# A change to a kernel

A Trainium2 kernel in raw Bass. Each change is traced through the code before it is run; then its result is given, and at the end why.

## The inputs

From the reference program:

~~~python
D_MODEL = 1024
BATCH = 1
SEQ = 256
DEPTH = 1
PLE_DIM = 256
DIFF_HEADS = 4
DIFF_HEAD_DIM = 64
DIFF_WIDTH = DIFF_HEADS * 2 * DIFF_HEAD_DIM
MOBA_HEADS = 8
MOBA_HEAD_DIM = 64
MOBA_WIDTH = MOBA_HEADS * MOBA_HEAD_DIM
MOBA_BLOCK = 256
MOBA_TOPK = 3
ROT_DIM = 16
ROPE_THETA = 500000.0
Q_CHUNK = 128
N_BRANCHES = 2
IN_COLS = 4 * DIFF_WIDTH + 4 * MOBA_WIDTH + N_BRANCHES * D_MODEL
EPS = 1e-6
SUBLN_EPS = 1e-5
D_MIX = D_MODEL
HEAD_DIM = 64
NSA_HEADS = 8
NSA_KV_HEADS = 2
NSA_WIDTH = NSA_HEADS * HEAD_DIM
KV_W = NSA_KV_HEADS * HEAD_DIM
CONV_GROUPS = 8
CONV_WIDTH = D_MIX - NSA_WIDTH
CONV_K = 3
CMP_BLK = 32
CMP_STRIDE = 16
SEL_BLK = 64
SEL_TOPN = 8
WINDOW = 512
Q_BLK = 64
FORCE_SCORE = 1e4
REL_BUCKETS = 32
REL_MAX_DIST = 128
PEER_HEADS = 8
PEER_NKEYS = 128
PEER_EXPERTS = PEER_NKEYS * PEER_NKEYS
PEER_QDIM = 128
PEER_TOPK = 16
PEER_CHUNK = 128
IN_COLS_2 = sum(IN_SIZES)
SPLIT_POINTS = tuple(int(v) for v in np.cumsum(IN_SIZES)[:-1])
def setup_inputs(seed=0):
    out = dict(first_inputs(seed))
    for name, value in second_inputs(seed + 1).items():
        if name != "x":
            out[name + "_2"] = value
    return out
def setup_inputs(seed=0):
    import zlib
    import numpy as np
    out = dict(_drawn_inputs(seed))
    spreads = {}
    factors = {'norm_g': 4.678,
     'lambda_k1': 6.171,
     'lambda_q2': 6.301,
     'lambda_k2': 2.765,
     'subln_g': 8.0,
     'ln_ffn_g_2': 4.019,
     'cmp_pe_k_2': 8.0,
     'cmp_pe_v_2': 3.416,
     'norm_attn_g_2': 4.507,
     'norm_conv_g_2': 4.831}
    for name, (base, spread) in spreads.items():
        noise = np.random.default_rng([zlib.crc32(name.encode()), seed]).standard_normal(out[name].shape)
        drawn = base * np.exp(spread * noise) if base else spread * noise
        out[name] = __import__('jax').numpy.asarray(drawn.astype(out[name].dtype))
    for name, factor in factors.items():
        out[name] = (out[name] * factor).astype(out[name].dtype)
    return out
~~~

## The kernel

This version passes the check below. Parts that the changes do not touch are left out, as marked.

~~~python
from contextlib import ExitStack
import numpy as np
import concourse.bass as bass
from concourse import mybir
F32 = mybir.dt.float32
F32R = mybir.dt.float32r
BF16 = mybir.dt.bfloat16
U32 = mybir.dt.uint32
ALU = mybir.AluOpType
ACT = mybir.ActivationFunctionType
AX = mybir.AxisListType.X
P = 128
T = 256
TT = T // P
D = 1024
KC = D // P
DH = 64
# ... lines 18 to 34 left out
RING = 4
HSLOT = D // 2
# ... lines 37 to 45 left out
def plan():
# ... lines 47 to 101 left out
    for s in steps:
        k = {"proj": SLOTS_OF.get(s[-1], 1), "ple": 2, "merge": 8, "out1": 8, "gate": 8,
             "cmpk": 1, "cmpv": 1, "out2": 8, "wq": 8}.get(s[0], 0)
# ... lines 105 to 107 left out
NSLOT = len(SLOTS)
SLOT_AT = {}
for _n, (_s, _i) in enumerate(SLOTS):
    SLOT_AT.setdefault(_s, _n)
# ... lines 112 to 118 stand in the diff
QUADS = T // 4
COPY_LAG = 4
GRP = 16
# ... lines 122 to 138 left out
def block_program(nc, x_t, p_t, params, consts, weights, c_rows, mods, w2k, w2v, pe, keys, u_t, v_rows, final_rows,
                  bias_one, c_dram, bias_dram, g_dram, out_t):
    with ExitStack() as ctx:
        def sb(name, shape, dt=F32):
            return ctx.enter_context(nc.sbuf_tensor(name, shape, dt))
        def sem(name):
            return ctx.enter_context(nc.semaphore(name))
        psum = ctx.enter_context(nc.psum_tensor("psum", [P, 8, 512], F32))
# ... lines 147 to 155 left out
        ident = sb("ident", [P, P])
        iota = sb("iota", [P, P])
        ones = sb("ones", [P, P])
# ... lines 159 to 161 left out
        std = sb("std", [P, T])
        rstd = sb("rstd", [P, T])
        small = sb("small", [P, 64])
# ... lines 165 to 171 left out
        eps_c = sb("eps_c", [P, 3])
        def pcol(name, a=0, n=1):
            return par[:, PAR[name][0] + a:PAR[name][0] + a + n]
        def blk(a, n=1):
            return arena[:, a, :] if n == 1 else arena[:, a:a + n, :]
# ... lines 177 to 179 left out
        SC, PT, EX, SQ, MERGED, PLE, PTOK, TAB, MSK, REL = 72, 78, 88, 94, 102, 110, 118, 120, 122, 124
# ... lines 181 to 207 left out
        junk = s_sb[:, 0:D]
        c_act = s_sb[:, 2560:2560 + D]
        late_junk, late_c_act = s_sb[:, 2816:2816 + D], flat(124, 4)
        def sc_of(p):
            return flat(SC + 3 * (p % 2), 3).rearrange("p (m c) -> p m c", m=2)
        def ex_of(p):
            return flat(EX + 3 * (p % 2), 3).rearrange("p (m c) -> p m c", m=2)
        def pt_of(p):
# ... lines 216 to 221 stand in the diff
            return s_sb[:, n * i:n * i + n].rearrange("p (m h k) -> p m h k", m=2, h=HEADS)
        def cmp_of(k):
            return flat(P - 16 + 8 * k, 8).rearrange("p (h k a) -> p h k a", h=HEADS, k=TOPK)
# ... lines 225 to 229 left out
        sel_1, sel_2 = psum[:, 4, 0:T], psum[:, 4, T:2 * T]
        sel_w = [psum[:, 5, T * x:T * x + T] for x in range(2)]
# ... lines 232 to 259 left out
        small_in = sem("small_in")
# ... lines 261 to 264 left out
        const_set = sem("const_set")
# ... lines 266 to 270 left out
        a_done = sem("a_done")
        a_read = sem("a_read")
        v_done = sem("v_done")
        v_read = sem("v_read")
# ... lines 275 to 284 left out
        t_ready = sem("t_ready")
        th_done = sem("th_done")
        part_hi = sem("part_hi")
        part_lo = sem("part_lo")
# ... lines 289 to 297 stand in the diff
        rstd_ready = sem("rstd_ready")
        h_ready = sem("h_ready")
        cos_done = sem("cos_done")
# ... lines 301 to 360 left out
        row_rstd = sem("row_rstd")
        out_ready = sem("out_ready")
        stored = sem("stored")
# ... lines 364 to 372 stand in the diff
            elif k == "proj":
                a_order += [s]
                if s[1] in FIRST1:
                    v_order += [("rope", s[1])]
            elif k in ("pv", "gates"):
                a_order += [s]
            elif k == "subln":
                a_order += [s + (j,) for j in range(2)]
            elif k in ("ple", "gate", "wq"):
                a_order += [s + (j,) for j in range(KC)]
            elif k in ("cmpk", "cmpv"):
                a_order += [s + (0,)]
# ... lines 385 to 392 left out
        AT = {s: n for n, s in enumerate(a_order)}
        rope_blocks = [n for n in FIRST1 if n[1] in "qk" and n[0] in "dm"]
        VT = {s: n for n, s in enumerate(v_order)}
        NA, NVB = len(a_order), len(v_order)
        NORM_BASE = {0: 0, 2: 8, 3: 16}
        def filled(*s):
            return AT[s] + 1
# ... lines 400 to 474 left out
        def _(sp):
# ... lines 476 to 490 left out
            for name, dst in (("ident", ident[:, :]), ("iota", iota[:, :]), ("valid", valid[:, :]),
                              ("cos", cos_t), ("sin", sin_t), ("mask", mask), ("perm", perm)):
                sp.dma_start(dst, consts[:, CST[name][0]:CST[name][1]]).then_inc(small_in, 16)
            sp.dma_start(rel_c[0:33, :], consts[0:33, CST["rev"][0]:CST["rev"][1]]).then_inc(small_in, 16)
# ... lines 495 to 507 left out
            def load_tile(src, base, s, n, waits):
                for who, value in waits:
                    sp.wait_ge(who, value)
                sp.dma_start(ring[:, (base + s) % RING, :], src[n]).then_inc(slot_in[(base + s) % RING], 16)
# ... lines 512 to 544 left out
        def _(pe_):
# ... lines 546 to 549 left out
            def take_a(n):
                nonlocal filled_a
                filled_a = n
                if n >= 2:
                    pe_.wait_ge(a_read, n - 1)
                return abuf(n)
            def take_v(n):
                if n >= 4:
                    pe_.wait_ge(v_read, n - 3)
                return vbuf(n)
            def mm(out, lhs, rhs, start, stop, **kw):
                return nc.tensor.matmul(out, lhs, rhs, start=start, stop=stop, **kw)
            filled_a = 0
            def fill_wait(count):
                if not count:
                    return
                n = filled_a + 1
                pe_.wait_ge(const_set, 1)
                pe_.wait_ge(small_in, 16 * 8)
                pe_.wait_ge(a_read, n - 1)
                for _ in range(count):
                    mm(psum[:, n % 2, 0:P], ones[:, :], ident[:, :], True, True)
            def sum_squares(n, sq, chunks, ready):
                out = take_a(n)
                for c in range(chunks):
# ... lines 575 to 594 stand in the diff
                for c in range(chunks):
                    ready(c)
                    last = mm(out, w[:, width + c * P:width + c * P + P], rhs[:, c, :], c == 0, c == chunks - 1)
                last.then_inc(done, 1)
            def split_mms(out, half, at, rhs, first, last):
                w1, w0 = w_hi[:, half, at:at + P], w_lo[:, half, at:at + P]
                mm(out, w1, rhs[0], first, False)
                mm(out, w1, rhs[1], False, False)
                return mm(out, w0, rhs[0], False, last)
# ... lines 604 to 632 left out
            def rope_turn(b):
                pe_.wait_ge(small_in, 16 * 8)
                pe_.wait_ge(a_read, filled("proj", rope_blocks[b]))
                out = take_v(VT[("rope", rope_blocks[b])])
                mm(out, perm, blk(RAW + b), True, True).then_inc(v_done, 1)
            pending = []
            for s in STEPS:
                kind = s[0]
                fill_wait(FILLERS.get(s, 0))
# ... lines 642 to 647 stand in the diff
                    k = s[1]
# ... lines 649 to 664 stand in the diff
                    jobs, width, cols = ROWS[s[1]]
                    k0, slots = SPLIT[SLOT_AT[s]], SLOTS_OF.get(s[1], 1)
                    take, at, done = (take_v, VT, v_done) if jobs == 4 else (take_a, AT, a_done)
# ... lines 668 to 670 left out
                    for x in range(2 * slots):
                        half = half_ready(k0 + x // 2, x % 2)
                        for j in range(jobs):
                            i, col = (j // 2, (j % 2) * T) if jobs == 4 else (j, 0)
# ... lines 675 to 686 left out
                elif kind == "proj":
                    base = 0 if s[1] in FIRST1 + FILL1 else 8
                    if s[1] in ("dq0", "nq0"):
                        split_pair(AT[s], SPLIT[SLOT_AT[s]], lambda c, base=base: pe_.wait_ge(h_ready, base + c + 1))
                    elif s[1] not in ("dq1", "nq1"):
                        split_projection(AT[s], SPLIT[SLOT_AT[s]], lambda c, base=base: pe_.wait_ge(h_ready, base + c + 1))
# ... lines 693 to 696 left out
                elif kind == "gates":
                    pe_.wait_ge(a_read, filled("proj", "gt"))
# ... lines 699 to 701 left out
                    last.then_inc(a_done, 1)
                elif kind == "scores":
# ... lines 704 to 706 left out
                    if p < 8:
                        pe_.wait_ge(rope_done, 16)
                        pe_.wait_ge(v_read, VT[("proj", "mv", 3)] + 1)
# ... lines 710 to 712 left out
                    else:
                        pe_.wait_ge(a_read, filled("proj", "kw"))
                        pe_.wait_ge(v_read, VT["out1", KC - 1] + 1)
                        q, k = blk(NQ + (p - 8) // 2), blk(KS if p % 2 == 0 else KW)
                    if p >= 2:
                        pe_.wait_ge(masked_done, p - 1)
                    out = scb(p)
                    for m in range(2):
                        r = slice(DH * m, DH * m + DH)
                        mm(out[:, m, 0:P], q[r, 0:P], k[r, 0:P], True, True)
                        last = mm(out[:, m, P:TRI], q[r, P:T], k[r, :], True, True)
                    last.then_inc(scores_done, 1)
                elif kind == "turn":
                    p = s[1]
                    pe_.wait_ge(probs_done, p + 1)
                    if p:
                        pe_.wait_ge(pt_done, p if p < 10 else p + 1)
                    if p == 9:
# ... lines 731 to 736 stand in the diff
                                                       ex_of(p)[:, m, c * P:c * P + P], ident[:, :])
                    last.then_inc(turn_done, 1)
                elif kind == "pv":
                    p = s[1]
                    pe_.wait_ge(pt_done, p + 1 if p < 8 else p + 2)
                    if p < 8:
                        pe_.wait_ge(v_read, VT[("proj", "dv" if p < 4 else "mv", 3)] + 1)
                    out = take_a(AT[s])
                    pt = pt_of(p)
                    if p < 4:
                        v = flat(DV, 4).rearrange("p (i n) -> p i n", i=TT)
                        mm(out, v[:, 0, P * p:P * p + P], pt[:, 0, 0:T], True, False)
# ... lines 749 to 755 left out
                    else:
                        pe_.wait_ge(a_read, filled("proj", "nv", TT - 1))
# ... lines 758 to 765 left out
                    last.then_inc(a_done, 1)
                elif kind == "subln":
                    for j in range(2):
                        pe_.wait_ge(osq_done, 2 * j + 2)
                        take_a(AT[s + (j,)])
                        mm(psum[:, AT[s + (j,)] % 2, :], ones[:, :], flat(SQ + 2 * j, 2), True, True).then_inc(a_done, 1)
# ... lines 772 to 797 left out
                elif kind in ("cmpk", "cmpv"):
                    which = 0 if kind == "cmpk" else 1
                    w1 = slot_ready(SLOT_AT[s])
                    pe_.wait_ge(a_read, filled("proj", ("kc", "vc")[which]))
# ... lines 802 to 807 left out
                    last.then_inc(a_done, 1)
                elif kind in ("cmpk1", "cmpv1"):
                    s = (kind[:4],)
                    which = 0 if kind == "cmpk1" else 1
                    pe_.wait_ge(a_read, filled(*s, 0))
                    out = take_a(AT[s + (1,)])
                    if which == 0:
                        for g in range(2):
                            last = mm(out[DH * g:DH * g + DH, 0:CMP_PAD], w2s[:, 0, :], h1[:, 0, g, :], True, True)
                    else:
                        for r in range(4):
                            for g in range(2):
                                last = mm(out[32 * r:32 * r + 32, DH * g:DH * g + DH], h1[:, 1, g, :], w2s[:, 1, :],
                                          True, True)
                    last.then_inc(a_done, 1)
                elif kind == "cmps":
# ... lines 824 to 830 stand in the diff
                                at = (i * 4 + r) * CMP_PAD
                                last = mm(psum[:, 6 + g, at:at + CMP_PAD], blk(NQ + r)[DH * g:DH * g + DH, P * i:P * i + P],
                                          kct[DH * g:DH * g + DH, :], True, True)
                    last.then_inc(cmp_step, 1)
                elif kind == "cmpt":
                    pe_.wait_ge(cmp_vec, 8)
                    pe_.wait_ge(pt_done, 10)
                    for g in range(2):
                        for i in range(TT):
                            last = nc.tensor.transpose(turned[:, g, P * i:P * i + P], csc[:, i, g, :], ident[:, :])
                    last.then_inc(cmp_step, 1)
                elif kind == "mix":
                    counts = ((6, 8, 10, 11), (5, 7, 9, 12))[s[1]]
                    sum_squares(AT[s], blk(SQ + 4 * s[1], 4), 4, lambda c, n=counts: pe_.wait_ge(osq_done, n[c]))
                    if s[1]:
                        split_pair(VT["out2", 0], first_wq - KC, part_ready("out2"), take_v, v_done, (0,))
                elif kind == "wq":
                    split_pair(AT["wq", 0], first_wq, lambda c: pe_.wait_ge(h_ready, 16 + c + 1))
# ... lines 849 to 851 left out
                elif kind == "route":
                    pe_.wait_ge(peer_in, 16)
                    pe_.wait_ge(v_read, NVB)
                    for x in range(4):
# ... lines 856 to 858 left out
                        for m in range(2):
                            for j in range(4):
                                hd = first + j
                                pe_.wait_ge(a_read, filled("wq", hd))
# ... lines 863 to 975 left out
        def _(act):
            def empty(n, dst, func=ACT.Copy, cols=None, **kw):
                act.wait_ge(a_done, n + 1)
                src = abuf(n) if cols is None else abuf(n)[:, 0:cols]
                nc.scalar.activation(dst, src, func, **kw).then_inc(a_read, 1)
# ... lines 981 to 992 left out
            def high(half, src):
                nc.scalar.activation(w_hi[:, half, :], src, ACT.Copy).then_inc(hi_done, 1)
# ... lines 995 to 1012 left out
            def high_parts(kind, chunks):
                for c in chunks:
                    src, made, free = part_of(kind, c)
                    act.wait_ge(*made)
                    act.wait_ge(*free)
                    nc.scalar.activation(h_hi[:, c, :], src, ACT.Copy).then_inc(part_hi, 1)
            def norm_square(k, c):
                if k:
                    act.wait_ge(*{2: (x_ready, c + 1), 3: (v_read, VT[("out2", c)] + 1)}[k])
                if k == 2 and c == 0:
                    act.wait_ge(sub_done, 12)
                if k and c == 0:
                    act.wait_ge(a_done, filled(*{2: ("subln", 1), 3: ("mix", 1)}[k]))
# ... lines 1026 to 1033 left out
            act.wait_ge(const_set, 2)
            nc.scalar.activation(small[:, 58:60], eps_c[:, 0:2], ACT.Sqrt)
            for s in STEPS:
# ... lines 1037 to 1041 left out
                if kind in WIDE:
                    for j in range(KC):
# ... lines 1044 to 1048 left out
                        if kind == "gate":
                            act.wait_ge(v_read, VT[("merge", 2 * j + 1)] + 1)
# ... lines 1051 to 1055 left out
                if kind == "lam":
                    act.wait_ge(lam_step, 2)
                    nc.scalar.activation(small[:, 2:4], small[:, 0:2], ACT.Exp).then_inc(cact_ready, 1)
# ... lines 1059 to 1061 left out
                elif kind == "norm":
                    k = s[1]
                    for c in {0: range(KC), 2: (), 3: (KC - 1,)}[k]:
                        if k == 0:
                            act.wait_ge(x_in[c // 4], 16)
                        norm_square(k, c)
# ... lines 1068 to 1082 stand in the diff
                    if k:
                        second = (first_2 if k == 2 else first_wq) + 1
                        high_slot(second, 1, SLOT_OF_SPLIT[second])
# ... lines 1086 to 1088 left out
                    for c in range(KC):
                        act.wait_ge(t_ready, first + c + 1)
                        if c == 0 and k:
                            act.wait_ge(*((a_done, filled("gate", 7)) if k == 2 else (v_done, VT["out2", 7] + 1)))
                        t = blk(NTMP[k] + c)
                        if k:
                            sh = (0 if k == 2 else 24) + c
                            nc.scalar.activation(h_hi[:, c, :], t, ACT.Identity, bias=mod[:, sh:sh + 1]).then_inc(th_done, 1)
                        else:
                            nc.scalar.activation(h_hi[:, c, :], t, ACT.Copy).then_inc(th_done, 1)
                elif s == ("x1", 0):
                    act.wait_ge(x1_ssq, 1)
                    act.wait_ge(x_ready, KC)
                    nc.scalar.activation(blk(PLE), psum[:, 7, 0:T], ACT.Sqrt, scale=1.0 / D, bias=eps_c[:, 0:1])\
                        .then_inc(x1_std, 1)
                elif kind == "proj" and s[1] in ("dv", "mv"):
                    pass
                elif kind == "gates":
                    act.wait_ge(a_done, AT[s] + 1)
                    nc.scalar.activation(gsig[:, :, :], abuf(AT[s]).rearrange("p (i n) -> p i n", i=TT)[:, :, 0:24],
                                         ACT.Sigmoid).then_inc(a_read, 1)
                elif kind == "proj" and s[1] == "nv":
                    for j in range(TT):
                        empty(AT[s + (j,)], blk(NV + j))
                    nc.scalar.activation(small[:, 58:60], eps_c[:, 0:2], ACT.Sigmoid)
                elif kind == "proj" and s[1] in ("kc", "vc"):
                    act.wait_ge(a_done, AT[s] + 1)
                    win = win_of(0 if s[1] == "kc" else 1)
                    for g in range(2):
                        src = abuf(AT[s])[DH * g:DH * g + DH, :]
# ... lines 1119 to 1125 left out
                elif kind == "soft":
# ... lines 1127 to 1130 left out
                    for m in range(2):
                        for i in range(TT):
                            cols = slice(0, P) if i == 0 else slice(P, TRI)
                            n = 2 * m + i
                            nc.scalar.activation(ex_of(p)[:, m, cols], sc_of(p)[:, m, cols], ACT.Exp,
                                                 bias=nmax[:, p % 2, n:n + 1], accum_out=sums[:, p % 2, n:n + 1])\
# ... lines 1137 to 1139 left out
                elif kind == "turn":
                    p = s[1]
                    act.wait_ge(turn_done, p + 1)
                    if p >= 3:
                        act.wait_ge(a_done, filled("pv", p - 3) if p < 11 else filled("pv", (p - 3) | 1))
# ... lines 1145 to 1150 left out
                elif kind == "pv":
                    p = s[1]
                    if p == 9:
                        act.wait_ge(mod_done, MODS_B)
# ... lines 1155 to 1161 stand in the diff
                        act.wait_ge(x1_ssq, 1)
                        square(blk(OT + 4 + (p - 9) // 2), blk(SQ + 4 + (p - 9) // 2), osq_done)
                elif kind == "subln":
                    for j in range(2):
                        n = AT[s + (j,)]
                        act.wait_ge(a_done, n + 1)
                        nc.scalar.activation(flat(SQ + 2 * j, 2), psum[:, n % 2, :], ACT.Sqrt, scale=1.0 / P,
                                             bias=eps_c[:, 1:2]).then_inc(a_read, 1)
# ... lines 1170 to 1173 left out
                elif kind in ("cmpk", "cmpv"):
                    which = 0 if kind == "cmpk" else 1
                    n = AT[s + (0,)]
                    act.wait_ge(a_done, n + 1)
# ... lines 1178 to 1181 left out
                    nc.scalar.activation(h1[:, which, :, 0:CMP_N], hid[:, 0:2, :], ACT.Gelu_apprx_tanh,
                                         bias=pebias[:, which:which + 1]).then_inc(a_read, 1)
                elif kind in ("cmpk1", "cmpv1"):
# ... lines 1185 to 1187 left out
                    else:
                        n = AT[s + (1,)]
                        act.wait_ge(a_done, n + 1)
# ... lines 1191 to 1198 left out
                elif kind == "conv" and s[1]:
                    b = s[1] - 1
                    act.wait_ge(conv_done, b + 1)
                    square(blk(OT + b), blk(SQ + b), osq_done)
# ... lines 1203 to 1205 left out
                elif kind == "mix":
                    if s[1] == 0:
                        act.wait_ge(a_done, filled("gates"))
                        act.wait_ge(conv_done, 4)
# ... lines 1210 to 1216 stand in the diff
                elif kind == "route":
                    for n in range(2):
                        high_u(n, n, True)
                    for x in range(4):
                        i, first = x // 2, 4 * (x % 2)
                        act.wait_ge(key_done, x + 1)
                        banks = psum[:, 2 + 2 * (x % 2):4 + 2 * (x % 2), :]
# ... lines 1224 to 1245 left out
            def third_weights(s, q):
                act.wait_ge(hot2_ready, q + 1)
                for t in range(4):
                    col = sel_w2[:, 4 * q + t:4 * q + t + 1] if isinstance(q, int) else sel_w2[:, bass.ds(q * 4 + t, 1)]
# ... lines 1250 to 1255 left out
            def copy_quad(s, q, more):
# ... lines 1257 to 1260 left out
                nc.scalar.activation(dst, late_of(psum[:, GBANKS[s], :]), ACT.Copy).then_inc(g_read, 1)
# ... lines 1262 to 1334 left out
            def row_root(i):
                act.wait_ge(row_ssq, i + 1)
                nc.scalar.activation(small[:, 22 + i:23 + i], small[:, 20 + i:21 + i], ACT.Sqrt, scale=1.0 / D,
                                     bias=eps_c[:, 0:1]).then_inc(row_std, 1)
# ... lines 1339 to 1345 left out
        def _(pool):
# ... lines 1347 to 1358 left out
            for s in STEPS:
# ... lines 1360 to 1365 left out
                while k_lo <= ahead(s):
                    src = ring[:, SLOT_OF_SPLIT[k_lo] % RING, HSLOT:D]
                    low(k_lo, (2 * k_lo + 1) % 4, src, 2 * k_lo + 2, lo1_done)
                    k_lo += 1
                if kind in WIDE:
                    for j in range(KC):
                        while k_lo <= ahead_in(s, j):
                            src = ring[:, SLOT_OF_SPLIT[k_lo] % RING, HSLOT:D]
# ... lines 1374 to 1396 left out
                elif kind == "proj" and s[1] in rope_blocks:
                    b = rope_blocks.index(s[1])
                    pool.wait_ge(small_in, 16 * 8)
                    pool.wait_ge(a_read, filled(*s))
# ... lines 1401 to 1432 left out
                elif kind == "conv":
                    for b in s[1:]:
                        pool.wait_ge(a_read, filled("proj", f"ch{b}"))
                        nc.gpsimd.tensor_tensor(blk(CONV + 4 + b), blk(CONV + 4 + b), blk(CONV + 8 + b), ALU.mult)\
                            .then_inc(z_done, 1)
                    for b in s[1:]:
                        pool.wait_ge(conv_step, 3 * b + 3)
                        pool.wait_ge(a_read, filled("proj", f"cb{b}"))
# ... lines 1441 to 1447 left out
            def low_tile(s, n):
                src, k = ring[:, (NSLOT + s) % RING, :], NSPLIT + s
# ... lines 1450 to 1460 left out
            pool.dma_start(late_c_act, c_dram.to_broadcast([P, D])).then_inc(cact_in, 16)
# ... lines 1462 to 1479 left out
        @block.vector
        def _(dve):
# ... lines 1482 to 1487 stand in the diff
                dve.wait_ge(rstd_ready, ready)
            def low(half, src, hi_value):
                dve.wait_ge(hi_done, hi_value)
                v.tensor_tensor(w_lo[:, half, :], src, w_hi[:, half, :].bitcast(F32), ALU.subtract)\
                    .then_inc(lo0_done, 1)
            def modulation(m):
                src, b = mod_at(m)
# ... lines 1495 to 1504 left out
            def rope(b):
# ... lines 1506 to 1508 left out
                v.tensor_tensor(tmp, vbuf(n), sin_t, ALU.mult).then_inc(v_read, 1)
                dve.wait_ge(v_read, n + 1)
                dve.wait_ge(cos_done, b + 1)
                v.tensor_tensor(blk(QK + b), blk(QK + b), tmp, ALU.add).then_inc(rope_done, 1)
            v.memset(ones[:, :], 1.0).then_inc(const_set, 1)
            v.memset(eps_c[:, 0:1], EPS)
            v.memset(eps_c[:, 2:3], EPS * EPS)
            v.memset(eps_c[:, 1:2], SUBLN_EPS).then_inc(const_set, 1)
# ... lines 1517 to 1526 left out
            def weigh_square(c):
                dve.wait_ge(squared, NORM_BASE[2] + c + 1)
                dve.wait_ge(gain_step, 2)
                if c:
                    dve.wait_ge(squares_summed, c)
                    v.scalar_tensor_tensor(gain_sum, blk(SQ + c), gain_sq[:, c:c + 1], gain_sum, ALU.mult, ALU.add)\
                        .then_inc(squares_summed, 1)
                else:
                    v.tensor_scalar(gain_sum, blk(SQ), gain_sq[:, 0:1], None, ALU.mult).then_inc(squares_summed, 1)
            k_lo, ropes = 0, []
            for s in STEPS:
# ... lines 1538 to 1544 left out
                if kind == "small":
                    dve.wait_ge(rel_done, 1)
                    v.tensor_copy(bias_rows, psum[0:HEADS, 6, 0:TRI]).then_inc(rel_read, 1)
                elif kind == "lam":
                    for j in range(2):
                        a, b = pcol("lam", 128 * j, 64), pcol("lam", 128 * j + 64, 64)
                        v.tensor_tensor_reduce(s_sb[:, 2048 + 64 * j:2112 + 64 * j], a, b, 1.0, 0.0, ALU.mult, ALU.add,
                                               small[:, j:j + 1]).then_inc(lam_step, 1)
                    dve.wait_ge(cact_ready, 2)
                    v.tensor_tensor(small[:, 4:5], small[:, 3:4], small[:, 2:3], ALU.subtract).then_inc(lam_step, 1)
                    dve.wait_ge(lam_step, 3)
                    v.tensor_scalar(small[:, 5:6], small[:, 4:5], -LAM_INIT, None, ALU.add).then_inc(lam_step, 1)
                    v.tensor_scalar(small[:, 6:7], pcol("subln_g"), 1.0 - LAM_INIT, None, ALU.mult).then_inc(lam_step, 1)
                    fg = pcol("final_g", 0, KC)
                    v.tensor_tensor(gain_sq, fg, fg, ALU.mult).then_inc(gain_step, 1)
                    dve.wait_ge(gain_step, 1)
                    v.tensor_scalar(gain_sq, gain_sq, EPS, None, ALU.add).then_inc(gain_step, 1)
                elif kind == "norm":
# ... lines 1563 to 1570 left out
                        dve.wait_ge(mod_ready, 3)
                        dve.wait_ge(o_ready, 12)
                    if k == 2:
# ... lines 1574 to 1584 stand in the diff
                        if c < KC:
# ... lines 1586 to 1592 stand in the diff
                            t, hi, lo = blk(NTMP[k] + c - 1), h_hi[:, c - 1, :].bitcast(F32), h_lo[:, c - 1, :]
                            if k:
                                sh = (0 if k == 2 else 24) + c - 1
# ... lines 1596 to 1601 left out
                elif s == ("x1", 0):
                    dve.wait_ge(x1_std, 1)
                    v.reciprocal(blk(PLE + 1), blk(PLE)).then_inc(x1_rstd, 1)
# ... lines 1605 to 1613 left out
                elif kind == "proj" and s[1] in ("dv", "mv"):
# ... lines 1615 to 1618 left out
                    for j in range(4):
                        n = VT[s + (j,)]
                        dve.wait_ge(v_done, n + 1)
                        v.tensor_copy(rows[:, j // 2, (j % 2) * T:(j % 2) * T + T], vbuf(n)).then_inc(v_read, 1)
# ... lines 1623 to 1626 left out
                elif kind == "scores":
# ... lines 1628 to 1637 left out
                    else:
# ... lines 1639 to 1641 left out
                        bias = sheet[:, j:j + 5:4, :]
# ... lines 1643 to 1649 left out
                elif kind == "soft":
# ... lines 1651 to 1655 left out
                    v.reciprocal(rs, sums[:, p % 2, :]).then_inc(inv_done, 1)
                    dve.wait_ge(inv_done, p + 1)
                    if p < 4:
                        e = ex_of(p)
                        v.tensor_scalar(rs[:, 2:4], rs[:, 2:4], small[:, 5:6], None, ALU.mult).then_inc(lam_scaled, 1)
# ... lines 1661 to 1671 left out
                    elif p >= 8:
                        j, br = (p - 8) // 2, 1 + p % 2
                        g = gsig[:, :, :].rearrange("p i (h b) -> p h i b", b=3)[:, j:j + 5:4, :, br]
                        dve.wait_ge(a_read, filled("gates"))
# ... lines 1676 to 1691 left out
                elif kind == "merge":
                    for nb in range(KC):
# ... lines 1694 to 1698 left out
                        v.tensor_tensor(m_, vbuf(na), sa, ALU.mult).then_inc(v_read, 1)
                        dve.wait_ge(gates_ready, 3)
                        dve.wait_ge(v_done, nb_ + 1)
                        v.tensor_tensor(sb_, vbuf(nb_), sb_, ALU.mult).then_inc(v_read, 1)
                        dve.wait_ge(v_read, nb_ + 1)
                        v.tensor_tensor(m_, m_, sb_, ALU.add).then_inc(merged_ready, 1)
                elif kind == "out1":
                    for nb in range(KC):
# ... lines 1707 to 1709 left out
                        v.tensor_tensor(xres[:, nb, :], vbuf(n), xres[:, nb, :], ALU.add).then_inc(v_read, 1)
                elif kind == "gate":
# ... lines 1712 to 1717 left out
                    for nb in range(KC):
# ... lines 1719 to 1723 left out
                        dve.wait_ge(a_read, filled(*s, nb))
                        v.tensor_tensor(blk(PLE + nb), blk(PLE + nb), blk(SIG + nb), ALU.mult).then_inc(ple_step, 1)
                        dve.wait_ge(ple_step, nb + 1)
                        v.tensor_tensor(blk(MERGED + nb), xres[:, nb, :], blk(PLE + nb), ALU.add).then_inc(x_ready, 1)
                elif kind == "cmpk":
                    v.memset(flat(CBIAS, 2), NEG).then_inc(const_set, 1)
                    dve.wait_ge(const_set, 3)
# ... lines 1731 to 1733 left out
                elif kind == "cmps":
                    dve.wait_ge(cmp_step, 1)
                    dve.wait_ge(cmp_vec, 1)
                    for g in range(2):
                        src = psum[:, 6 + g, 0:T].rearrange("p (i c) -> p i c", i=TT)
# ... lines 1739 to 1750 left out
                    v.reciprocal(cst1[:, 2, :], cst1[:, 1, :]).then_inc(cmp_vec, 1)
                    dve.wait_ge(cmp_vec, 6)
                    for i in range(TT):
                        g = gsig[:, i, :].rearrange("p (h b) -> p h b", b=3)[:, :, 0]
                        dve.wait_ge(a_read, filled("gates"))
# ... lines 1756 to 1772 left out
                            .then_inc(conv_step, 1)
                elif kind == "mix":
                    j = s[1]
# ... lines 1776 to 1782 stand in the diff
                        v.scalar_tensor_tensor(o, o, g, rstd[:, :], ALU.mult, ALU.mult).then_inc(o_ready, 1)
                    if j:
                        low_parts("out2", range(4, KC))
                elif kind == "out2":
                    dve.wait_ge(mod_done, 24)
                    for nb in range(KC):
                        lows(ahead_in(s, nb))
                        if nb >= 3:
                            dve.wait_ge(squared, NORM_BASE[3] + nb - 1)
                            if nb > 3:
                                dve.wait_ge(squares_summed, 3 + nb)
                            v.tensor_tensor(blk(SQ), blk(SQ), blk(SQ + nb - 2), ALU.add).then_inc(squares_summed, 1)
# ... lines 1795 to 1798 left out
                        v.scalar_tensor_tensor(xres[:, nb, :], vbuf(n), mod[:, 16 + nb:17 + nb], xres[:, nb, :],
                                               ALU.mult, ALU.add).then_inc(v_read, 1)
# ... lines 1801 to 2034 left out
    at = np.cumsum([0, 512, 128, 128, 128, 128, 128, 128, 24, 512, 512, 512])
# ... lines 2036 to 2070 left out
        elif k in ("cmpk", "cmpv"):
# ... lines 2072 to 2077 left out
def kernel(**inputs):
# ... lines 2079 to 2082 left out
    def col(v):
# ... lines 2084 to 2125 left out
~~~

## The check

Each version is built for the chip and then run in the instruction-level simulator with its race detector on. The run must end, and the outputs must be finite and agree with the reference within bounds. A version can fail by a data race, a semaphore race, a deadlock, NaN or inf, wrong values, a read of memory that it has not written, or a refusal by the build. The simulator fills memory that was never written with NaN and refuses most reads of bytes that still belong to an earlier tile. The race detector takes semaphore waits and drains, with what follows from them, as order. Queue order serves between TensorE's matmuls and transposes, except in the row-tile case below; on another engine it does not order a compute instruction's write after an earlier compute instruction's read, whatever the distance. It also counts as data races, when nothing orders them, two engines on one PSUM bank and 32-partition quadrant, reads included; two matmuls from different row tiles of one tiling mode into one bank and quadrant; and two Pool instructions in which different Q7 cores both read or both write the same 16 partitions, the cores being counted from each operand's start partition. A wait on an engine's compute instruction covers its earlier compute instructions. Most reads of SBUF or PSUM bytes last written under another tensor's name are refused, padding included.

## Change 1, to the kernel above

~~~diff
--- before.py
+++ after.py
@@ -112,7 +112,7 @@
 SPLIT = {_n: _k for _k, _n in enumerate(n for n, (s, _) in enumerate(SLOTS) if s[0] not in ("ple", "cmpk", "cmpv"))}
 NSPLIT = len(SPLIT)
 SLOT_OF_SPLIT = {_k: _n for _n, _k in SPLIT.items()}
-FILLERS = {("turn", 4): 4, ("turn", 8): 4, ("wq",): 15}
+FILLERS = {("turn", 4): 4, ("turn", 8): 4, ("wq",): 9}
 POOL_TILES = 48
 MODS_A, MODS_B, MODS_C = 21, 33, 40
 LAST_MODS = [54 + 8 * i for i in range(8)]
@@ -216,6 +216,9 @@
             return flat(PT + 3 * (p % 3), 3).rearrange("p (m c) -> p m c", m=2)
         bias_rows = flat(SC, 2)[0:HEADS, 0:TRI]
         gain_sum = blk(OT)
+        root_at = {0: 48, 2: 50, 3: 52}
+        token_sum = psum[:, 6:8, T:T + 1]
+        token_row = psum[:, 6, 0:T]
         gain_sq, gain_both = small[:, 32:40], small[:, 40:48]
         def scores_of(i):
             n = 2 * HEADS * NKEYS
@@ -289,9 +292,12 @@
         x1_ready = sem("x1_ready")
         squared = sem("squared")
         squares_summed = sem("squares_summed")
-        both_ssq = sem("both_ssq")
+        token_ssq = sem("token_ssq")
+        token_std = sem("token_std")
+        token_inv = sem("token_inv")
+        token_diag = sem("token_diag")
+        token_rows = sem("token_rows")
         x1_ssq = sem("x1_ssq")
-        both_std = sem("both_std")
         x1_std = sem("x1_std")
         x1_rstd = sem("x1_rstd")
         gain_step = sem("gain_step")
@@ -364,9 +370,7 @@
         a_order, v_order = [], []
         for s in STEPS:
             k = s[0]
-            if k == "norm":
-                a_order += [s + ("ssq",)] if s[1] != 2 else []
-            elif k == "proj" and s[1] in ("dv", "mv"):
+            if k == "proj" and s[1] in ("dv", "mv"):
                 v_order += [s + (j,) for j in range(4)]
             elif k == "proj" and s[1] in ROWS:
                 a_order += [s + (j,) for j in range(TT)]
@@ -575,20 +579,24 @@
                     ready(c)
                     last = mm(out, ones[:, :], sq[:, c, :], c == 0, c == chunks - 1)
                 last.then_inc(a_done, 1)
-            def summed_squares(k):
+            def token_squares(k):
                 if k == 2:
                     pe_.wait_ge(pt_done, 8)
                     pe_.wait_ge(gain_step, 2)
-                    out = psum[:, 6, 0:T]
-                else:
-                    out = take_a(AT[("norm", 3, "ssq")])
-                pe_.wait_ge(squares_summed, 6 if k == 2 else 11)
-                mm(out, ones[:, :], gain_sum if k == 2 else blk(SQ), True, False)
-                for c in (6, 7):
-                    pe_.wait_ge(squared, NORM_BASE[k] + c + 1)
-                    lhs = gain_sq[:, c:c + 1].to_broadcast([P, P]) if k == 2 else ones[:, :]
-                    last = mm(out, lhs, blk(SQ + c), False, c == 7)
-                last.then_inc(both_ssq if k == 2 else a_done, 1)
+                if k:
+                    pe_.wait_ge(squares_summed, 6 if k == 2 else 11)
+                terms = {0: range(KC), 2: (None, 6, 7), 3: (None, 6, 7)}[k]
+                for c in terms:
+                    if c is not None:
+                        pe_.wait_ge(squared, NORM_BASE[k] + c + 1)
+                    sq = blk(SQ + c) if c is not None else gain_sum if k == 2 else blk(SQ)
+                    col = gain_sq[:, c:c + 1] if k == 2 and c is not None else ones[:, 0:1]
+                    for i in range(TT):
+                        last = mm(psum[:, 6 + i, T:T + 1], sq[:, P * i:P * i + P], col, c == terms[0], c == terms[-1])
+                last.then_inc(token_ssq, 1)
+            def token_spread(k):
+                pe_.wait_ge(token_diag, {0: 1, 2: 2, 3: 3}[k])
+                mm(token_row, ones[:, :], std[:, :], True, True).then_inc(token_rows, 1)
             def projection(n, slot, chunks, width, rhs, ready, take, done):
                 w = slot_ready(slot)
                 out = take(n)
@@ -642,6 +650,7 @@
                 if kind == "small":
                     pe_.wait_ge(small_in, 16 * 8)
                     pe_.wait_ge(par_in, 16)
+                    pe_.wait_ge(t_ready, KC)
                     rel = par[0:33, PAR["rel"][0]:PAR["rel"][1]]
                     mm(psum[0:HEADS, 6, 0:TRI], rel, rel_c[0:33, 0:TRI], True, True).then_inc(rel_done, 1)
                 elif kind == "norm":
@@ -649,16 +658,23 @@
                     pe_.wait_ge(const_set, 1)
                     if k == 0:
                         for _ in range(10):
-                            mm(psum[:, 7, 0:P], ones[:, :], ones[:, :], True, True)
-                        sum_squares(AT[s + ("ssq",)], blk(SQ, 8), KC, lambda c: pe_.wait_ge(squared, c + 1))
-                        for _ in range(14):
-                            mm(psum[:, 7, 0:P], ones[:, :], ones[:, :], True, True)
-                    else:
-                        summed_squares(k)
-                    if k == 2:
+                            mm(psum[:, 5, 0:P], ones[:, :], ones[:, :], True, True)
+                    token_squares(k)
+                    if k == 0:
+                        for _ in range(4):
+                            mm(psum[:, 5, 0:P], ones[:, :], ones[:, :], True, True)
+                        token_spread(k)
+                        for _ in range(10):
+                            mm(psum[:, 5, 0:P], ones[:, :], ones[:, :], True, True)
+                    elif k == 2:
                         for c in range(KC):
+                            if c == 2:
+                                token_spread(k)
                             last = mm(psum[:, 7, 0:T], ones[:, :], blk(SQ + c), c == 0, c == KC - 1)
                         last.then_inc(x1_ssq, 1)
+                    else:
+                        fill_wait(4)
+                        token_spread(k)
                 elif kind == "proj" and s[1] in ROWS:
                     while pending:
                         rope_turn(pending.pop(0))
@@ -731,6 +747,8 @@
                         pe_.wait_ge(cmp_vec, 2)
                     if p == 0:
                         pe_.wait_ge(rel_read, 1)
+                    if p == 8:
+                        pe_.wait_ge(t_ready, 2 * KC)
                     for m in range(1 if p < 4 else 2):
                         for c in range(3):
                             last = nc.tensor.transpose(turned[:, m, c * P:c * P + P],
@@ -824,7 +842,6 @@
                     pe_.wait_ge(a_read, filled("cmpk", 1))
                     pe_.wait_ge(pt_done, 9)
                     pe_.wait_ge(x1_std, 1)
-                    pe_.wait_ge(both_std, 1)
                     for g in range(2):
                         for i in range(TT):
                             for r in range(4):
@@ -1068,15 +1085,12 @@
                     if k == 0:
                         highs(0)
                         high_slot(1, 0, 1)
-                    if k:
-                        act.wait_ge(rstd_ready, {2: 1, 3: 4}[k])
                     if k == 2:
                         nc.scalar.activation(small[:, 56:58], eps_c[:, 0:2], ACT.Sqrt)
-                        act.wait_ge(both_ssq, 1)
-                        nc.scalar.activation(std[:, :], psum[:, 6, 0:T], ACT.Sqrt, scale=1.0 / D, bias=eps_c[:, 2:3])\
-                            .then_inc(both_std, 1)
-                    else:
-                        empty(AT[s + ("ssq",)], std[:, :], ACT.Sqrt, scale=1.0 / D, bias=eps_c[:, 0:1])
+                    act.wait_ge(token_ssq, {0: 1, 2: 2, 3: 3}[k])
+                    at, e = root_at[k], 2 if k == 2 else 0
+                    nc.scalar.activation(small[:, at:at + 2].unsqueeze(2), token_sum, ACT.Sqrt, scale=1.0 / D,
+                                         bias=eps_c[:, e:e + 1]).then_inc(token_std, 1)
                     if k == 0:
                         high_slot(1, 1, 1)
                         k_hi = 2
@@ -1155,7 +1169,7 @@
                     empty(AT[s], blk(OT + (p if p < 8 else 4 + (p - 9) // 2)))
                     if p < 4:
                         act.wait_ge(a_read, filled("pv", p))
-                        act.wait_ge(a_done, filled("norm", 0, "ssq"))
+                        act.wait_ge(token_ssq, 1)
                         square(blk(OT + p), blk(SQ + p), osq_done)
                     if p > 8:
                         act.wait_ge(a_read, filled("pv", p))
@@ -1210,7 +1224,7 @@
                         square(blk(OT + 3), blk(SQ + 3), osq_done)
                     else:
                         high_parts("out2", range(4))
-                    act.wait_ge(rstd_ready, 2 + s[1])
+                    act.wait_ge(*((rstd_ready, 1) if s[1] else (token_rows, 2)))
                     empty(AT[s], std[:, :], ACT.Sqrt, scale=1.0 / 512, bias=eps_c[:, 0:1])
                     if s[1]:
                         high_parts("out2", range(4, KC))
@@ -1482,6 +1496,17 @@
             v = nc.vector
             def bc(ap, shape):
                 return ap.to_broadcast(shape)
+            def token_inverse(k):
+                n, at = {0: 1, 2: 2, 3: 3}[k], root_at[k]
+                dve.wait_ge(const_set, 1)
+                dve.wait_ge(small_in, 16 * 8)
+                dve.wait_ge(token_std, n)
+                v.reciprocal(small[:, at:at + 2], small[:, at:at + 2]).then_inc(token_inv, 1)
+                dve.wait_ge(token_inv, n)
+                for i in range(TT):
+                    last = v.tensor_scalar(std[:, P * i:P * i + P], ident[:, :], small[:, at + i:at + i + 1], None, ALU.mult)
+                last.then_inc(token_diag, 1)
+                dve.wait_ge(token_rows, n)
             def inverse(std_value, ready):
                 dve.wait_ge(a_read, std_value)
                 v.reciprocal(rstd[:, :], std[:, :]).then_inc(rstd_ready, 1)
@@ -1574,11 +1599,9 @@
                         dve.wait_ge(h_ready, 8)
                         dve.wait_ge(x_ready, 8)
                         dve.wait_ge(a_done, filled("gate", KC - 1))
-                        dve.wait_ge(both_std, 1)
-                        v.reciprocal(rstd[:, :], std[:, :]).then_inc(rstd_ready, 1)
-                        dve.wait_ge(rstd_ready, 2)
+                        token_inverse(k)
                     else:
-                        inverse(filled(*s, "ssq"), {0: 1, 3: 5}[k])
+                        token_inverse(k)
                         lows(ahead(s))
                     first = {0: 0, 2: 8, 3: 16}[k]
                     for c in range(KC + 1):
@@ -1586,7 +1609,7 @@
                             t = blk(NTMP[k] + c)
                             gain = {0: pcol("norm_g", c), 2: gain_both[:, c:c + 1], 3: gm[:, 1, c:c + 1]}[k]
                             src = blk(MERGED + c) if k == 2 else xres[:, c, :]
-                            v.scalar_tensor_tensor(t, src, gain, rstd[:, :], ALU.mult, ALU.mult)\
+                            v.scalar_tensor_tensor(t, src, gain, token_row, ALU.mult, ALU.mult)\
                                 .then_inc(t_ready, 1)
                         if c:
                             dve.wait_ge(th_done, first + c)
@@ -1776,7 +1799,7 @@
                     if j:
                         low_parts("out2", range(4))
                         dve.wait_ge(o_ready, 8)
-                    inverse(filled(*s), 3 + j)
+                    inverse(filled(*s), 1 + j)
                     for c in range(4):
                         g = pcol(("conv_g", "attn_g")[j], c)
                         o = blk(OT + 4 * j + c)
~~~

### Trace

1. The hunks in order.
   - FILLERS: `("wq",): 15` becomes 9.
   - New names: `root_at` (columns 48 to 53 of `small`), `token_sum = psum[:, 6:8, T:T + 1]`, and `token_row = psum[:, 6, 0:T]`.
   - Semaphores: `both_ssq` and `both_std` go. `token_ssq`, `token_std`, `token_inv`, `token_diag` and `token_rows` come.
   - `a_order` loses the norm entries.
   - PE: `summed_squares` becomes `token_squares` and `token_spread`.
   - PE "small" gains a wait on `t_ready`. The PE norm step is rewritten, with its k = 0 fillers in bank 5.
   - PE turn 8 gains `t_ready, 2 * KC`. "cmps" loses `both_std`.
   - ACT: the norm root now reads `token_sum` into `small`. The pv wait becomes `token_ssq, 1`. The mix wait changes.
   - DVE: `token_inverse` is added, the norm scale reads `token_row`, and the `rstd_ready` counts are renumbered.

2. Arithmetic and shapes of `token_squares`. The statement `mm(psum[:, 6 + i, T:T + 1], sq[:, P * i:P * i + P], col, ...)` has a 128x128 stationary operand and a 128x1 moving operand. It gives 128 tokens by 1. For k = 0, eight chunks go to bank 6 (i = 0) and bank 7 (i = 1), with start at c = 0 and stop at c = 7. Does interleaving two open groups clear bits? The two groups lie in different banks, and the Trainium skill's PSUM page limits a `first_mm` clear to one bank, so each sum survives. For k = 2 the terms are None, 6, 7. The first uses the weighted `gain_sum` with ones, and the later ones use `gain_sq[:, c:c + 1]`, which are the same three products as before.

3. The spread. DVE forms `std` as `ident` times the reciprocal, per block i of 128 columns, so column 128i + t holds only 1/root of token t, on partition t. `mm(token_row, ones, std)` sums down the partitions, and every partition receives the row. It replaces `rstd` correctly. For k = 2 the eps is column 2 of `eps_c`, as before.

4. Semaphore counts. `token_ssq`, `token_std`, `token_inv`, `token_diag` and `token_rows` each rise once per norm, to 1, 2 and 3. The waits use {0: 1, 2: 2, 3: 3}. `token_diag` rises on the last of the two `tensor_scalar` instructions, and a wait on an engine's compute instruction covers its earlier compute instructions. `rstd_ready` is now raised only by the two mixes: `inverse(filled(*s), 1 + j)` waits for 1 and then 2, and ACT's mix 1 waits for 1. These agree.

5. Does `std` get overwritten while in use? In mix 0 ACT writes `std` after `token_rows, 2`, so PE has finished reading the k = 2 diagonal. In mix 1 ACT waits for `rstd_ready, 1`, so the mix 0 reciprocal is done. For k = 3 DVE writes `std` after its own mix 1 reciprocal, for which `dve.wait_ge(rstd_ready, ready)` stood. From k = 0 to k = 2, DVE itself waited for `token_rows, 1`. These close.

6. Bank 6 and bank 7 at k = 0. ACT reads `token_sum`, banks 6 and 7, after `token_ssq, 1`. PE next issues four fillers to `psum[:, 5, 0:P]`, a different bank. `token_spread` then writes bank 6 after `token_diag, 1`, which follows `token_std, 1`, hence ACT's read. The ten fillers after it are again in bank 5, while DVE reads bank 6. No clash. The later bank 6 matmul in "small" waits for `t_ready, KC`, so DVE's reads of `token_row` are over. Where "small" stands in STEPS is in left-out lines.

7. Bank 7 at k = 2. PE runs `token_squares(2)`, whose last matmul does `last.then_inc(token_ssq, 1)`. It then enters:
   `for c in range(KC): if c == 2: token_spread(k)` and
   `last = mm(psum[:, 7, 0:T], ones[:, :], blk(SQ + c), c == 0, c == KC - 1)`.
   Trip c = 0 writes bank 7, columns 0 to 255, with no wait before it. Trip c = 1 does the same. Only at c = 2 does `pe_.wait_ge(token_diag, 2)` stand.
   Meanwhile ACT does `act.wait_ge(token_ssq, 2)` and reads `token_sum`, that is, column 256 of banks 6 and 7.

8. Is there an order between that read and trips 0 and 1? The read is ordered after `token_squares`. Trips 0 and 1 are behind the same matmul in PE's queue and wait on nothing that ACT raises. The first chain from ACT back to PE is `token_std`, then `token_inv` and `token_diag`, met only at c = 2. The columns differ (0 to 255 against 256), but all sit in one 2 KiB bank and both accesses span all four quadrants. The Trainium skill's PSUM page states that a TensorE write and a ScalarE read on one bank and quadrant collide even at disjoint columns, and the check counts that as a data race. The suspicion holds. The `first_mm` clear at c = 0 touches only bits, so the sum's data is not the trouble.

9. Could an earlier wait close it? ACT's preceding instruction in this step is the dummy `Sqrt` on `small[:, 56:58]`, which signals nothing. The hunk prints the PE lines from the end of `token_squares` through c = 1 without a gap, so no unseen wait stands between them.

10. The rest at k = 2 and 3. DVE reads `token_row` in bank 6 while trips 2 to 7 write bank 7, which are separate banks. Turn 8 waits for `t_ready, 2 * KC`, so DVE has left bank 6. ACT's x1 root reads bank 7 after `x1_ssq`, and "cmps" waits for `x1_std`. At k = 3 `fill_wait(4)` targets bank `n % 2`, 0 or 1, clear of 6 and 7.

11. Weighing. The counts, the arithmetic and the reuse of `std` hold. One fault stands on every schedule: at norm 2 the matmuls c = 0 and c = 1 into bank 7 are unordered with ACT's read of `token_sum` in bank 7. The forecast is a data race reported as a PSUM bank conflict.

Verdict before the run: it fails with a data race (chance of passing: 5 in 100).

### Result

The version failed with a data race.

~~~text
PsumBankConflict: PSUM bank conflict (core 0): Activation READ(psum) and the earlier PE WRITE(psum) both use PSUM bank 7, partitions 0-31, and nothing orders them: the earlier instruction is PE instruction #1908 and engine Activation is only synchronized with PE instructions through #1906.
Prior Instruction I-3591 :  PE Matmult out=[dt.float32@psum_set+3584:[[4096, 128], [1, 256]]] in=[dt.float32@arena_set+24320:[[32768, 128], [1, 256]], dt.float32@ones_set:[[128, 128], [1, 128]]] start_tensor_calc=False stop_tensor_calc=False tile_size=(128, 128) tile_position=(0, 0) 
Current Instruction I-7853 : ACT Activation wait:S[token_ssq]>=2 out=[dt.float32@small_set+50:[[64, 128], [1, 2]]] in=[dt.float32@psum_set+3328:[[4096, 128], [512, 2]], dt.float32@eps_c_set+2:[[3, 128], [1, 1]], 0.0009765625, 0] func=ActivationFunctionType.Sqrt  update:S[token_std]++1
~~~

## Trying a fix

Steps 7 and 8 found this fault. PE is known through #1906, the end of `token_squares(2)`; #1908 is trip c = 1, since 24320 / 256 = 95 = `SQ` + 1. It writes bank 7 at 3584, unordered with ACT's `token_sum` read from 3328. Trip c = 0 needs a preceding wait on `token_std`.

~~~diff
--- before.py
+++ after.py
@@ -668,4 +668,5 @@
                             mm(psum[:, 5, 0:P], ones[:, :], ones[:, :], True, True)
                     elif k == 2:
+                        pe_.wait_ge(token_std, 2)
                         for c in range(KC):
                             if c == 2:
~~~

`token_std` reaches 2 only when ACT has finished reading banks 6 and 7, so both early trips now follow that read. No count changes. The wait adds no cycle: ACT's root needs only `token_ssq` from this PE step, and `token_diag, 2` at c = 2 already depended on `token_std`. Norms 0 and 3 place their fillers in other banks. The remaining risk is a later fault hidden behind this one, around turn 8 or norm 3. Chance of passing: 85 in 100.

The patched version passed the check.

The run confirms that ordering the two early trips after ACT's read clears the report, and that no second fault stood behind it in the simulator; the patched version was not run on a chip. The patch cures the fault. It gives up the overlap of trips 0 and 1 with ACT's root, and keeps their overlap with DVE's reciprocal. Calling `token_spread(k)` before the loop would also order them, but would put them behind DVE's diagonal as well.

## Why change 1 failed

The deciding rule stands in the check and in the Trainium skill's PSUM page: two engines on one bank and quadrant need an order, whatever the columns. Before the change different banks protected these lines: at `k == 2` `summed_squares` wrote bank 6 and ACT's root read bank 6, while the loop wrote bank 7. `token_sum` spread the sum over both.

A chip would be exposed too: the page measures a TensorE write against a ScalarE read at disjoint columns as `PSUM_COLLISION`, and colliding reads mostly return wrong data. Whether this kernel's timing overlaps there was not run.

The trace in hindsight. The forecast was right, and steps 7 and 8 decided it. Step 6 left the place of "small" in STEPS to unprinted lines, and step 5 took the `rstd_ready` wait in `inverse` as enough for `std` at k = 3; the pass of the patched version is consistent with both.

To carry over. When a PSUM result moves to spare columns of a bank, check every other engine's access to that whole bank and quadrant: matmuls queued after the producer into that bank and quadrant must be ordered with the reader by a wait, direct or through other engines, even at disjoint columns.
